# A change to a kernel

A Trainium2 kernel in raw Bass. Each change is traced through the code before it is run; then its result is given, and at the end why.

## The inputs

From the reference program:

~~~python
D_MODEL = 1024
BATCH = 1
SEQ = 512
DEPTH = 1
CHUNK = 64
D_MIX = D_MODEL
GM_GROUPS = 8
GM_GROUP_DIM = 64
GM_WIDTH = GM_GROUPS * GM_GROUP_DIM
GM_BLOCK = 128
DN_HEADS = 4
DN_HEAD_DIM = 128
DN_WIDTH = DN_HEADS * DN_HEAD_DIM
DN_CONV = 4
D_IN = 2 * GM_WIDTH + 4 * DN_WIDTH + 2 * DN_HEADS
D_FF = 2816
EPS = 1e-6
N_META = 16
BLOCK = 128
PAD = BLOCK - N_META
HEAD_DIM = 64
SB_HEADS = 8
SB_WIDTH = SB_HEADS * HEAD_DIM
SWA_Q_HEADS = 16
SWA_KV_HEADS = 2
SWA_GROUP = SWA_Q_HEADS // SWA_KV_HEADS
SWA_WIDTH = SWA_Q_HEADS * HEAD_DIM
SWA_KV_WIDTH = SWA_KV_HEADS * HEAD_DIM
WINDOW = 128
ROPE_THETA = 10000.0
RMS_EPS = 1e-6
SPLITS = (SB_WIDTH, SB_WIDTH, SB_WIDTH, SWA_WIDTH, SWA_KV_WIDTH, SWA_KV_WIDTH, SB_WIDTH, SWA_WIDTH, D_MODEL, D_MODEL)
IN_COLS = sum(SPLITS)
_drawn_inputs = setup_inputs
def setup_inputs(seed=0):
    out = dict(first_inputs(seed))
    for name, value in second_inputs(seed + 1).items():
        if name != "x":
            out[name + "_2"] = value
    return out
def setup_inputs(seed=0):
    import zlib
    import numpy as np
    out = dict(_drawn_inputs(seed))
    spreads = {}
    factors = {'gm_ln_g': 3.445,
     'gm_ln_b': 8.0,
     'dn_norm': 3.304,
     'ffn2_norm': 3.352,
     'norm_gain_2': 8.0,
     'attn_sinks_2': 8.0,
     'final_norm_gain_2': 2.702}
    for name, (base, spread) in spreads.items():
        noise = np.random.default_rng([zlib.crc32(name.encode()), seed]).standard_normal(out[name].shape)
        drawn = base * np.exp(spread * noise) if base else spread * noise
        out[name] = __import__('jax').numpy.asarray(drawn.astype(out[name].dtype))
    for name, factor in factors.items():
        out[name] = (out[name] * factor).astype(out[name].dtype)
    return out
~~~

## The kernel

This version passes the check below. Parts that the changes do not touch are left out, as marked.

~~~python
from contextlib import ExitStack
import numpy as np
import concourse.bass as bass
from concourse import mybir
P = 128
F32 = mybir.dt.float32
F32R = mybir.dt.float32r
ALU = mybir.AluOpType
ACT = mybir.ActivationFunctionType
AX_X = mybir.AxisListType.X
T = 512
D = 1024
KD = D // P
# ... lines 14 to 18 left out
META = 16
TM = META + T
CH = 64
NC = T // CH
H = 4
LEVELS = 6
GG = 8
HD = 64
NEG = -1e30
V_FFN1, V_MIX, V_FFN2, V_FIN1, V_N2, V_DN, V_CONV = 0, 8, 16, 24, 32, 40, 41
# ... lines 29 to 31 left out
N_MIX = N_FFN1 + 3 * FP
MIX_SLABS = (4, 5, 6, 7, 8, 9, 2, 3, 0, 1, 10, 11)
N_OUT1 = N_MIX + len(MIX_SLABS)
N_FFN2 = N_OUT1 + 4
# ... lines 36 to 40 left out
def constants():
# ... lines 42 to 44 left out
    ones = np.ones((P, P))
    base = [np.eye(P), ones, np.full((P, 8), 1e-6)]
    neg = lambda keep: np.where(keep, 0.0, NEG)
    mix = [same & (i <= j), same, (i // CH == 0) * ones, (i // CH == 1) * ones, neg(same & (i <= j)), neg(same & (j < i))]
# ... lines 49 to 51 left out
    att = [np.ones((P, 384)), j < i, neg(j < i), prev, own, (np.arange(T)[None, :] % META != META - 1) * np.ones((P, T))]
    half = HD // 2
    rot = np.zeros((P, P))
    for m in range(P):
        if m % HD < half:
# ... lines 57 to 60 left out
    for g in range(2):
        dup = np.zeros((P, P))
        for m in range(P):
            dup[g * HD + m % HD, m] = 1.0
# ... lines 65 to 70 left out
def program(nc, a, out):
    with ExitStack() as ctx:
        sem = lambda name: ctx.enter_context(nc.semaphore(name))
        cursor = [(nc.sbuf_base + 31) // 32 * 32]
        def sb(name, shape, dt=F32):
            t = nc.alloc_sbuf_tensor_at(name, shape, dt, offset=cursor[0])
            cursor[0] += (4 * int(np.prod(shape[1:])) + 31) // 32 * 32
            return t
# ... lines 79 to 85 left out
        ident, ones, epsc = base_c[:, 0:P], base_c[:, P:2 * P], base_c[:, 2 * P:2 * P + 1]
        rows_at = cursor[0]
        rows = sb("rows", [P, P])
        cols = sb("cols", [P, P])
# ... lines 90 to 94 left out
        sq = sb("sq", [P, 2, T])
        smalls_at = cursor[0]
        sumsq = sb("sumsq", [P, TM])
        gs = sb("gs", [P, 2, T])
# ... lines 99 to 101 left out
        sums2 = gs[:, 0]
# ... lines 103 to 128 left out
        vb = sb("vb", [P, H, T])
        kb_at = cursor[0]
        kb = sb("kb", [P, H, T])
        kd = sb("kd", [P, H, T])
        Z = sb("Z", [P, H, T])
# ... lines 134 to 140 left out
        zT = sb("zT", [P, 4, T])
# ... lines 142 to 163 left out
        yh = lambda k: ya_hi[:, k] if k < 4 else yb_hi[:, k - 4]
        yl = lambda k: ya_lo0[:] if k < 1 else ya_lo1[:, k - 1] if k < 4 else yb_lo[:, k - 4]
# ... lines 166 to 175 left out
        Qs = sb("Qs", [P, 4, T])
        Ks = sb("Ks", [P, 4, TM])
        Vs = sb("Vs", [P, TT, T])
        Vm = sb("Vm", [META, T])
        zs = sb("zs", [P, 12, T])
        qw_at = cursor[0]
        Qw = sb("Qw", [P, 8, T])
        Kw = sb("Kw", [P, 2, TM])
        Vw = sb("Vw", [P, TT, P])
# ... lines 185 to 190 stand in the diff
        dup_k = [ropec[:, (1 + 2 * g) * P:(2 + 2 * g) * P] for g in range(2)]
        rot_k = [ropec[:, (2 + 2 * g) * P:(3 + 2 * g) * P] for g in range(2)]
        cosT, sinT = ropec[:, 5 * P:5 * P + TM], ropec[:, 5 * P + TM:]
        kraw = sb("kraw", [P, TM])
        cursor[0] = work_at
# ... lines 196 to 202 stand in the diff
        cursor[0] = region
        g_lowt = sb("g_lowt", [P, 12, T])
        ost_at = region
        cursor[0] = qw_at
        g_hight = sb("g_hight", [P, 4, T])
        asb_hi = sb("asb_hi", [P, 4, T], F32R)
        asb_lo = sb("asb_lo", [P, 4, T], F32R)
        mg_lo = sb("mg_lo", [P, KD, T], F32R)
# ... lines 211 to 217 left out
        banks = [ctx.enter_context(nc.psum_tensor(f"bank{i}", [P, 512], F32)) for i in range(8)]
# ... lines 219 to 227 left out
        hi_done, split_done = sem("hi_done"), sem("split_done")
        eighths = sem("eighths")
        xT_mm, x_ready, cols_ready = sem("xT_mm"), sem("x_ready"), sem("cols_ready")
# ... lines 231 to 251 left out
        vn_mm, vn_done, su_mm, s_done, o_mm, f_ev, ya_mul = (
            sem(s) for s in ("vn_mm", "vn_done", "su_mm", "s_done", "o_mm", "f_ev", "ya_mul"))
        ob_done, ob_sq, ob_mm, ob_rn, ob_nrm, yb_done, y_hi, y_lo = (
            sem(s) for s in ("ob_done", "ob_sq", "ob_mm", "ob_rn", "ob_nrm", "yb_done", "y_hi", "y_lo"))
# ... lines 256 to 266 left out
        vw_mm, vg_done, kb_done = sem("vw_mm"), sem("vg_done"), sem("kb_done")
        pq_ev, pt_ev, th_done = sem("pq_ev"), sem("pt_ev"), sem("th_done")
# ... lines 269 to 271 left out
        def gain(q, d):
            at = (V_FFN1, V_MIX, V_FFN2, V_FG2)[q] + d
            return cols[:, at:at + 1]
# ... lines 275 to 278 left out
        vwf = gs[:].rearrange("p a b -> p (a b)")[:, 0:TM]
        w3 = lambda u: (gs[:, 0], gs[:, 1], hf[:, 0])[u % 3]
        block = ctx.enter_context(nc.Block())
        @block.sync
        def _(sp):
            def load(n, src, slot=None):
                slot = n % 2 if slot is None else slot
                if not isinstance(n, int) or n >= 2:
                    sp.wait_ge(split_done, n - 1)
# ... lines 288 to 329 left out
            columns(N_OUT1, a["w_out"][0], range(4))
# ... lines 331 to 349 left out
        def _(pool):
            parts = pool.alloc_register("high_parts")
            def split(n, slot, loads):
# ... lines 353 to 361 left out
                nc.gpsimd.tensor_tensor(w_lo[:, slot], raw[:, slot], w_hi[:, slot].bitcast(F32), ALU.subtract).then_inc(split_done, 1)
            pool.wait_ge(split_done, 1)
# ... lines 364 to 373 left out
            for h in range(H):
                e = (sq, hf)[h % 2]
# ... lines 376 to 379 left out
                nc.gpsimd.tensor_tensor(quarters(e[:, 0]), quarters(gs[:, 0]), over4(neg_incl), ALU.add).then_inc(arg_done, 1)
                nc.gpsimd.tensor_tensor(quarters(e[:, 1]), over4(neg_strict), quarters(gs[:, 0]), ALU.subtract).then_inc(arg_done, 1)
# ... lines 382 to 387 left out
            for t in range(TT):
                nc.gpsimd.tensor_scalar(vtok[:, t], vtok[:, t], mv[:, t, 0:1], rln[:, t:t + 1], ALU.subtract, ALU.mult).then_inc(ln_app, 1)
# ... lines 390 to 397 left out
        def _(act):
            A = nc.scalar.activation
            def high(q, d):
                act.wait_ge(x_ready, 8 * q + d + 1)
                nc.scalar.mul(xn_hi[:, d, META:TM], xT[:, d], gain(q, d)).then_inc(xhi_done, 1)
            def square(q, d):
                if 8 * q + d >= 2:
                    act.wait_ge(acc_done, 8 * q + d - 1)
                A(sq[:, d % 2], xT[:, d], ACT.Square).then_inc(sq_done, 1)
# ... lines 407 to 417 left out
            def ffn(base):
                def pair(i, guard):
                    for f in range(2):
                        act.wait_ge(f_gate, base + 2 * i + f + 1)
                        A(gs[:, f], gs[:, f], ACT.Silu).then_inc(f_silu, 1)
                    for f in range(2):
                        act.wait_ge(f_mul, base + 2 * i + f + 1)
                        dst = h_hi[:, bass.ds(2 * i + f, 1), :] if guard else h_hi[:, f:f + 1, :]
                        nc.scalar.copy(dst.rearrange("p a t -> p (a t)"), hf[:, f]).then_inc(f_hi, 1)
                pair(0, False)
                if base == 0:
                    act.wait_ge(meta_dve, 2)
                    nc.scalar.copy(xn_hi[:, :, 0:META], meta_f[:]).then_inc(meta_act, 1)
# ... lines 431 to 434 left out
            nc.scalar.copy(w_hi[:, 0], raw[:, 0]).then_inc(hi_done, 1)
            for name, r, n in (("mix_norm", V_MIX, 8), ("ffn2_norm", V_FFN2, 8), ("norm_gain_2", V_N2, 8), ("dn_norm", V_DN, 1)):
# ... lines 437 to 459 left out
            nc.scalar.copy(wba_hi[:, 0:KD * 8], wba[:].rearrange("p k c -> p (k c)")).then_inc(ba_split, 1)
            act.preload_act_table(ACT.Silu)
            for j in range(12):
                if j == 8:
# ... lines 464 to 480 left out
                    def l2_root(i):
# ... lines 482 to 484 left out
                        A(gs[:, i % 2], banks[4 + i % 2][:], ACT.Ln, bias=epsc).then_inc(l2rn, 1)
                        act.wait_ge(l2rn, 2 * i + 1)
                        A(gs[:, i % 2], gs[:, i % 2], ACT.Exp, scale=-0.5).then_inc(l2rn, 1)
                    for i in range(9):
                        if i < 8:
# ... lines 490 to 492 left out
                            A(sq[:, i % 2], qkv[:, i], ACT.Square).then_inc(l2sq, 1)
# ... lines 494 to 499 left out
            def gate_ev(j):
                t = j % 4
                act.wait_ge(eighths, 8 * (N_MIX + 6) + 4 * (j // 2) + 4)
                nc.scalar.mul(vtok[:, t, (j // 4) * SC:(j // 4 + 1) * SC], banks[(7, 0, 1, 7)[j // 2]][:, (j % 2) * SC:(j % 2 + 1) * SC],
                              rtok[:, t:t + 1]).then_inc(va_done, 1)
            for h in range(H):
# ... lines 506 to 511 left out
                nc.scalar.copy(gs[:, 0], banks[2][:]).then_inc(rs_done, 1)
# ... lines 513 to 515 left out
                A(gs[:, 1], gs[:, 0], ACT.Exp).then_inc(er_done, 1)
                for part, bias in ((0, s_ngc), (1, s_c[:, 0])):
                    act.wait_ge(arg_done, 2 * h + part + 1)
                    for p in range(4):
                        e = (sq, hf)[h % 2][:, part, p * P:(p + 1) * P]
                        A(e, e, ACT.Exp,
                          bias=bias[:, 4 * h + p:4 * h + p + 1]).then_inc(exp_done, 1)
                for j in ((0, 1), (2, 3), (), (4, 5, 6, 7))[h]:
                    gate_ev(j)
# ... lines 525 to 527 left out
            for g in range(2):
# ... lines 529 to 533 left out
                for level in range(1, LEVELS):
                    for hh in range(2):
# ... lines 536 to 539 left out
                        nc.scalar.copy(Pp[:, hh], banks[hh][:]).then_inc(pp_copy, 1)
            for h in range(H):
                act.wait_ge(nw_mm, h + 1)
                nc.scalar.mul(kb[:, h], banks[6 + h % 2][:], -1.0).then_inc(nw_done, 1)
            for c in range(NC):
                if c >= 4:
                    act.wait_ge(ya_mul, 4)
                    nc.scalar.copy(yh(c - 4), ya[:, c - 4]).then_inc(y_hi, 1)
                act.wait_ge(fz_ev, c + 1)
                if c < 4:
                    A(gs[:, c % 2], gs[:, c % 2], ACT.Gelu_apprx_tanh).then_inc(f_ev, 1)
# ... lines 551 to 577 stand in the diff
            root(3)
            act.wait_ge(r4_st, 2)
            A(gs[:, 1], gs[:, 1], ACT.Ln, bias=epsc, scale=1.0 / D).then_inc(r4_ln, 1)
            act.wait_ge(r4_ln, 1)
            A(gs[:, 1], gs[:, 1], ACT.Exp, scale=-0.5).then_inc(r4_ln, 1)
            act.wait_ge(rt_done, 2)
            for s in range(2):
                for t in range(TT):
                    if t % 2 == 0:
                        act.wait_ge(eighths, 8 * (N_P2 + 4 + s) + 2 * t + 4)
                    nc.scalar.mul(Vs[:, t, s * SC:(s + 1) * SC], banks[4 + t // 2][:, SC * (t % 2):SC * (t % 2) + SC], rtok[:, t:t + 1]).then_inc(pt_ev, 1)
                nc.scalar.copy(Vm[:, s * SC:(s + 1) * SC], banks[6][0:META, 0:SC]).then_inc(pt_ev, 1)
            act.wait_ge(vw_mm, 2)
            nc.scalar.copy(Vw[:].rearrange("p a b -> p (a b)"), banks[4][:]).then_inc(pt_ev, 1)
            nc.scalar.copy(Vwm[:], banks[6][0:META, 0:P]).then_inc(pt_ev, 1)
            act.preload_act_table_set("natural_log_exp_and_others")
            act.wait_ge(zm_mm, 1)
            A(sq[:, 0], banks[2][:], ACT.Abs).then_inc(am_st, 1)
            act.wait_ge(am_st, 1)
            A(sq[:, 0], sq[:, 0], ACT.Exp, scale=-1.0).then_inc(am_st, 1)
            act.wait_ge(am_st, 2)
            A(sq[:, 0], sq[:, 0], ACT.Ln, bias=1.0).then_inc(am_st, 1)
            act.wait_ge(gm_st, 1)
            for step in range(32 + 3):
                u = step
                if u < 32:
# ... lines 604 to 607 left out
                    A(sq[:, u % 2, 0:n], banks[u % 2][:, 0:n], ACT.Abs).then_inc(a_st, 1)
                    act.wait_ge(a_st, 3 * u + 1)
                    A(sq[:, u % 2, 0:n], sq[:, u % 2, 0:n], ACT.Exp, scale=-1.0).then_inc(a_st, 1)
                    act.wait_ge(a_st, 3 * u + 2)
                    A(sq[:, u % 2, 0:n], sq[:, u % 2, 0:n], ACT.Ln, bias=1.0).then_inc(a_st, 1)
# ... lines 613 to 622 left out
                if 0 <= u < 32:
# ... lines 624 to 627 left out
                    nc.scalar.copy(wT[:, u % 2, 0:n], banks[2 + u % 2][:, 0:n]).then_inc(e_done, 1)
                    if u % 4 == 3:
# ... lines 630 to 633 left out
                        nc.scalar.copy(wTm[:], banks[5][0:META, :]).then_inc(em_done, 1)
# ... lines 635 to 639 left out
            def tanh(m):
                act.wait_ge(f2_ev, 12 + m + 1)
                A(gt(m), gt(m), ACT.Tanh, scale=0.5).then_inc(th_done, 1)
            for step in range(32 + 3):
# ... lines 644 to 655 left out
                if 0 <= v < 32:
                    act.wait_ge(x2_mm, v + 1)
                    if v >= 2:
                        act.wait_ge(pv2_mm, v - 1)
                    if v % 4:
                        nc.scalar.copy(wT[:, v % 2, 0:256], banks[2 + v % 2][:, 0:256]).then_inc(e2_done, 1)
                        nc.scalar.copy(wT[:, v % 2, 256:512], banks[2 + v % 2][:, 256:512]).then_inc(e2_done, 1)
                    else:
                        w2 = wT[:, v % 2].rearrange("p (a b c) -> p a b c", a=2, b=2)
                        b2 = banks[2 + v % 2][:].rearrange("p (a b c) -> p a b c", a=2, b=2)
                        nc.scalar.copy(w2[:, :, 1], b2[:, :, 1]).then_inc(e2_done, 1)
# ... lines 667 to 678 stand in the diff
                nc.scalar.copy(xn_hi[:, j, META:TM], zs[:, 4 + j]).then_inc(a_hi, 1)
            act.wait_ge(a_lo, 12)
            for m in range(KD):
                act.wait_ge(mg_done, m + 1)
                nc.scalar.mul(mg_hi[:, m], gt(m), 0.5).then_inc(mghi_done, 1)
            for half in range(2):
                for t in range(TT):
                    act.wait_ge(eighths, 8 * (N_OUT2 + 2 * half + 1) + 2 * t + 2)
                    if half or t:
                        act.wait_ge(fsq_done, 4 * half + t)
                    A(sq[:, 0], banks[(4, 0)[half] + t][:], ACT.Square, accum_out=tiny[:, 2 * t + half:2 * t + half + 1]).then_inc(fsq_done, 1)
# ... lines 690 to 697 left out
        def _(dve):
            V = nc.vector
            def low(q, d):
                dve.wait_ge(xhi_done, 8 * q + d + 1)
                V.scalar_tensor_tensor(out=xn_lo[:, d, META:TM], in0=xT[:, d], scalar=gain(q, d), in1=xn_hi[:, d, META:TM].bitcast(F32),
                                       op0=ALU.mult, op1=ALU.subtract).then_inc(xlo_done, 1)
            def add_square(q, d):
                dve.wait_ge(sq_done, 8 * q + d + 1)
                if d == 0:
                    V.tensor_copy(sums, sq[:, 0]).then_inc(acc_done, 1)
# ... lines 708 to 718 stand in the diff
                    if d == 0:
                        V.tensor_copy(total, sq[:, i]).then_inc(acc_done, 1)
# ... lines 721 to 726 stand in the diff
            def ffn(base, n0, q):
                def pair(i, guard):
                    for f in range(2):
                        dve.wait_ge(eighths, 8 * (n0 + 2 * i) + 4 * f + 4)
                        if guard:
                            dve.wait_ge(f_mul, base + 2 * i + f - 1)
                        V.tensor_tensor(gs[:, f], banks[f][:], rstd[:], ALU.mult).then_inc(f_gate, 1)
                    for f in range(2):
                        dve.wait_ge(eighths, 8 * (n0 + 2 * i + 1) + 4 * f + 4)
# ... lines 736 to 740 left out
                        V.tensor_tensor(hf[:, f], hf[:, f], gs[:, f], ALU.mult).then_inc(f_mul, 1)
                    for f in range(2):
                        dve.wait_ge(f_mul, base + 2 * i + f + 1)
                        dve.wait_ge(f_hi, base + 2 * i + f + 1)
                        at = bass.ds(2 * i + f, 1) if guard else slice(f, f + 1)
                        V.tensor_tensor(h_lo[:, at, :].rearrange("p a t -> p (a t)"), hf[:, f],
                                        h_hi[:, at, :].bitcast(F32).rearrange("p a t -> p (a t)"), ALU.subtract).then_inc(f_lo, 1)
# ... lines 748 to 753 left out
                for d in range(KD + 1):
                    if d < KD:
                        dve.wait_ge(eighths, 8 * (n0 + 3 * FP - 1) + d + 1)
                        V.scalar_tensor_tensor(out=xT[:, d], in0=banks[(d + 4) % 8][:], scalar=0.5, in1=xT[:, d],
                                               op0=ALU.mult, op1=ALU.add).then_inc(x_ready, 1)
                    if d:
                        norm_step(q + 1, d - 1)
            dve.wait_ge(hi_done, 1)
            V.tensor_tensor(w_lo[:, 0], raw[:, 0], w_hi[:, 0].bitcast(F32), ALU.subtract).then_inc(split_done, 1)
            dve.wait_ge(xT_mm, 1)
            V.tensor_copy(cols[:, 0:KD], banks[7][:, 0:KD]).then_inc(cols_ready, 1)
            dve.wait_ge(cols_ready, 1)
            for d in range(KD + 1):
                if d < KD:
                    dve.wait_ge(xT_mm, d + 2)
                    V.tensor_copy(xT[:, d], banks[d][:]).then_inc(x_ready, 1)
                if d:
                    dve.wait_ge(x_ready, d)
                    low(0, d - 1)
            for d in range(KD):
                add_square(0, d)
            dve.wait_ge(meta_act, 3)
            V.tensor_scalar(meta_in[:], meta_in[:], tiny[0:META, 2:3], None, ALU.mult).then_inc(meta_dve, 1)
            def meta_split():
                dve.wait_ge(meta_mm, 1)
                V.tensor_copy(cols[:, KD:ROWS], banks[6][:, KD:ROWS]).then_inc(cols_ready, 1)
                dve.wait_ge(cols_ready, 2)
                V.tensor_tensor(cols[:, V_FG2:V_FG2 + KD], cols[:, V_FIN1:V_FIN1 + KD], cols[:, V_N2:V_N2 + KD], ALU.mult).then_inc(cols_ready, 1)
                V.tensor_tensor(meta_f[:], banks[5][:, 0:KD * META].rearrange("p (k m) -> p k m", k=KD),
                                cols[:, V_N2:V_N2 + KD].unsqueeze(2).to_broadcast([P, KD, META]), ALU.mult).then_inc(meta_dve, 1)
                dve.wait_ge(meta_act, 4)
                dve.wait_ge(meta_dve, 2)
                V.tensor_tensor(xn_lo[:, :, 0:META], meta_f[:], xn_hi[:, :, 0:META].bitcast(F32), ALU.subtract).then_inc(meta_dve, 1)
# ... lines 787 to 789 left out
            V.tensor_tensor(wba_lo[:, 0:KD * 8], wba[:].rearrange("p k c -> p (k c)"), wba_hi[:, 0:KD * 8].bitcast(F32), ALU.subtract).then_inc(ba_split, 1)
# ... lines 791 to 793 left out
            for j in range(12):
# ... lines 795 to 802 left out
                tap = lambda i: cols[:, V_CONV + 12 * i + j:V_CONV + 12 * i + j + 1]
# ... lines 804 to 820 left out
                if j == 7:
# ... lines 822 to 838 left out
                    V.tensor_tensor(s_kd, s_c[:, 1], s_c[:, 0], ALU.subtract).then_inc(dve_sm, 1)
                    dve.wait_ge(act_sm, 6)
                    V.tensor_tensor(s_be, s_beta, s_eg, ALU.mult).then_inc(dve_sm, 1)
                if j == 9:
                    for i in range(8):
                        dve.wait_ge(l2rn, 2 * i + 2)
                        V.scalar_tensor_tensor(out=qkv[:, i], in0=qkv[:, i], scalar=P ** -0.5 if i < 4 else 1.0, in1=gs[:, i % 2],
# ... lines 846 to 848 left out
            for h in range(H):
                at = slice(4 * h, 4 * h + 4)
                e = (sq, hf)[h % 2]
# ... lines 852 to 855 left out
                V.tensor_tensor(quarters(vb[:, h]), quarters(banks[6][:]), per_block(s_beta[:, at]), ALU.mult).then_inc(vb_done, 1)
# ... lines 857 to 860 left out
                V.tensor_tensor(qT(h), qT(h), gs[:, 1], ALU.mult).then_inc(qd_done, 1)
                dve.wait_ge(exp_done, 8 * h + 8)
                for p in range(4):
                    c = slice(p * P, (p + 1) * P)
# ... lines 865 to 867 left out
            for g in range(2):
                for hh in range(2):
# ... lines 870 to 875 left out
                    V.tensor_tensor(quarters(Tm[:, hh]), over4(ident), quarters(Mm[:, hh]), ALU.subtract).then_inc(t_init, 1)
                for hh in range(2):
                    h = 2 * g + hh
                    dve.wait_ge(z_mm0, h + 1)
                    V.tensor_tensor(quarters(Z[:, h]), over4(ident), quarters(banks[2 + hh][:]), ALU.subtract).then_inc(z_sub, 1)
                for level in range(LEVELS):
# ... lines 882 to 889 left out
                    for hh in range(2 if level else 0):
# ... lines 891 to 895 left out
                        V.tensor_tensor(Z[:, h], Z[:, h], banks[2 + hh][:], ALU.subtract).then_inc(z_sub, 1)
                        if level < LEVELS - 1:
                            V.tensor_tensor(Tm[:, hh], Tm[:, hh], banks[4 + hh][:], ALU.subtract).then_inc(t_sub, 1)
# ... lines 899 to 909 left out
            def ya_low(m):
                dve.wait_ge(y_hi, m + 1)
                V.tensor_tensor(yl(m), ya[:, m], yh(m).bitcast(F32), ALU.subtract).then_inc(y_lo, 1)
            for c in range(NC):
                r = slice(CH * (c % 2), CH * (c % 2) + CH)
                dve.wait_ge(vn_mm, c + 1)
                V.tensor_copy(vnew[r], banks[4][r]).then_inc(vn_done, 1)
                if c < NC - 1:
# ... lines 918 to 920 left out
                    else:
                        dve.wait_ge(s_done, c)
                        for h in range(H):
                            hc = slice(h * P, (h + 1) * P)
# ... lines 925 to 928 left out
                if 1 <= c <= 4:
                    dve.wait_ge(f_ev, c)
                    dve.wait_ge(ya_done, c)
                    V.tensor_tensor(ya[:, c - 1], ya[:, c - 1], gs[:, (c - 1) % 2], ALU.mult).then_inc(ya_mul, 1)
                if c > 4:
                    ya_low(c - 5)
                if c == NC - 1:
                    ya_low(3)
                    dve.wait_ge(o_mm, NC)
                    for h in range(H):
                        V.tensor_copy(vb[:, h], banks[h][:]).then_inc(ob_done, 1)
                dve.wait_ge(eighths, 8 * (N_MIX + 8) + 4 * c + 4)
# ... lines 941 to 957 stand in the diff
                    V.tensor_tensor(xT[:, m], xT[:, m], banks[m % 4][:], ALU.add).then_inc(x_ready, 1)
# ... lines 959 to 964 stand in the diff
            V.tensor_tensor(gs[:, 1], gs[:, 1], rstd[:], ALU.mult).then_inc(r4_st, 1)
            V.memset(factor[:, 0:META], 1.0).then_inc(f_done, 1)
            dve.wait_ge(r4_ln, 2)
            V.tensor_tensor(factor_t, rstd[:], gs[:, 1], ALU.mult).then_inc(f_done, 1)
            dve.wait_ge(f_done, 2)
            for j in range(4):
                dve.wait_ge(eighths, 8 * N_P2 + 4 * j + 4)
                V.scalar_tensor_tensor(out=Qs[:, j], in0=banks[j][:], scalar=0.125, in1=factor_t, op0=ALU.mult, op1=ALU.mult).then_inc(pq_ev, 1)
                if j == 0:
                    token_factor(2)
            for j in range(6):
                dst = Ks[:, j] if j < 4 else kraw[:] if j == 4 else vwf
                dve.wait_ge(eighths, 8 * (N_P2 + 2) + 4 * j + 4 if j < 4 else 8 * (N_P2 + 6) + 4 * (j - 4) + 4)
                if j == 4:
                    dve.wait_ge(sq_done, 40)
                    for d in range(KD):
                        V.scalar_tensor_tensor(out=xT[:, d], in0=xT[:, d], scalar=cols[:, V_FIN1 + d:V_FIN1 + d + 1], in1=rstd[:],
                                               op0=ALU.mult, op1=ALU.mult).then_inc(x_ready, 1)
                    dve.wait_ge(att_in, 32)
                for half in range(2):
                    hc = slice(264 * half, 264 * half + 264)
                    V.tensor_tensor(dst[:, hc], banks[2 * (j % 2) + half][:, 0:264], factor[:, hc], ALU.mult).then_inc(pq_ev, 1)
            def rope_k(g):
# ... lines 988 to 991 left out
                for half in range(2):
                    hc = slice(264 * half, 264 * half + 264)
                    V.tensor_tensor(hf[:, half, 0:264], banks[(5, 7)[half]][:, 0:264], sinT[:, hc], ALU.mult).then_inc(kr_st, 1)
                    V.tensor_tensor(Kw[:, g, hc], banks[2 + half][:, 0:264], cosT[:, hc], ALU.mult).then_inc(kr_st, 1)
                for half in range(2):
                    hc = slice(264 * half, 264 * half + 264)
                    dve.wait_ge(kr_st, 4 * g + 2 * half + 2)
                    V.tensor_tensor(Kw[:, g, hc], Kw[:, g, hc], hf[:, half, 0:264], ALU.add).then_inc(kr_done, 1)
            def q_ev(j):
                dve.wait_ge(eighths, 8 * (N_P2 + 7) + 4 * j + 4)
                if j >= 2:
                    dve.wait_ge(rot_mm, j - 1)
                    dve.wait_ge(rp_st, 2 * (j - 1))
# ... lines 1005 to 1010 stand in the diff
                if j < 7:
                    q_ev(j + 1)
                dve.wait_ge(rot_mm, j + 1)
                dve.wait_ge(pq_ev, 16 + j + 1)
                if j < 2:
                    dve.wait_ge(kr_done, 2 + 2 * j)
                else:
                    dve.wait_ge(rope_done, j - 1)
                V.tensor_tensor(hf[:, j % 2], banks[(6, 4)[j % 2]][:], sinT[:, META:], ALU.mult).then_inc(rp_st, 1)
                V.tensor_tensor(Qw[:, j], gs[:, j % 2], cosT[:, META:], ALU.mult).then_inc(rp_st, 1)
                dve.wait_ge(rp_st, 2 * j + 2)
                V.tensor_tensor(Qw[:, j], Qw[:, j], hf[:, j % 2], ALU.add).then_inc(rope_done, 1)
                if j == 0:
                    rope_k(1)
# ... lines 1025 to 1036 stand in the diff
            dve.wait_ge(gm_st, 1)
            V.tensor_tensor_scan(gs[:, 0, ::-1], meta_mask[:, ::-1], hf[:, 0, ::-1], 0.0, ALU.mult, ALU.add).then_inc(gm_st, 1)
            dve.wait_ge(gm_st, 2)
            V.tensor_tensor(argm[:], banks[2][:], gs[:, 0], ALU.subtract).then_inc(gm_st, 1)
            dve.wait_ge(gm_st, 3)
            for u in range(32 + 4):
                if u < 32:
                    n = (u % 4 + 1) * P
                    bank = banks[u % 2]
# ... lines 1046 to 1048 left out
                    V.scalar_tensor_tensor(out=hf[:, 1, 0:n], in0=bank[:, 0:n], scalar=0.0, in1=sq[:, u % 2, 0:n], op0=ALU.max, op1=ALU.add).then_inc(d_st, 1)
# ... lines 1050 to 1057 left out
                    V.tensor_tensor(w, bank[:, 0:n], w, ALU.subtract).then_inc(d_st, 1)
                    dve.wait_ge(d_st, 4 * u + 4)
                    V.tensor_tensor(w[:, n - P:n], w[:, n - P:n], neg_diag, ALU.add).then_inc(g_done, 1)
                    if u % 4 == 3:
# ... lines 1062 to 1064 left out
                        V.tensor_tensor(wm[:, h % 2].rearrange("p (a b) -> p a b", a=4), argm[:].rearrange("p (j t h m) -> p j h t m", j=4, t=4, h=2)[:, h // 2, h % 2],
                                        ctok[:, 4 * h:4 * h + 4].unsqueeze(2).to_broadcast([P, 4, META]), ALU.subtract).then_inc(tm_done, 1)
                if u < 32 and (3 * u + 3) // 8 > 3 * u // 8:
                    gate_ev(3 * u // 8)
# ... lines 1069 to 1077 left out
            for step in range(32 + 4):
                v = step
                if v < 32:
# ... lines 1081 to 1099 left out
                    V.tensor_tensor(tiny[:, c + 4:c + 6], tiny[:, c + 2:c + 4], tiny[:, 32 + 2 * j:34 + 2 * j], ALU.subtract).then_inc(s2_done, 1)
# ... lines 1101 to 1112 left out
                    for i in range(2):
                        ins = V.tensor_scalar(s2[:, i, o:], s2[:, i, o:], tiny[:, 26 + i:27 + i], None, ALU.mult)
                    ins.then_inc(pn_done, 1)
                if step < 32 and (3 * step + 3) // 8 > 3 * step // 8:
                    if step < 3:
                        dve.wait_ge(bz_done, 4)
                    gate_ev(12 + 3 * step // 8)
                if step >= 7 and step % 4 == 3:
                    j = (step - 7) // 4
# ... lines 1122 to 1132 stand in the diff
                V.tensor_tensor(xn_lo[:, j, META:TM], zs[:, 4 + j], xn_hi[:, j, META:TM].bitcast(F32), ALU.subtract).then_inc(a_lo, 1)
            dve.wait_ge(th_done, 16)
            for half in range(2):
                for m in range(4 * half, 4 * half + 4):
                    dve.wait_ge(eighths, 8 * (N_BR + 3 * half) + 2 * (m % 4) + 2)
                    V.scalar_tensor_tensor(out=gt(m), in0=gt(m), scalar=1.0, in1=banks[m % 2][:], op0=ALU.add, op1=ALU.mult).then_inc(sb_ev, 1)
                for m in range(4 * half, 4 * half + 4):
                    dve.wait_ge(eighths, 8 * (N_BR + 3 * half + 1) + 4 * (m % 4) + 4)
                    if m >= 2:
# ... lines 1142 to 1148 left out
                    V.scalar_tensor_tensor(out=mg_lo[:, m], in0=gt(m), scalar=0.5, in1=mg_hi[:, m].bitcast(F32), op0=ALU.mult, op1=ALU.subtract).then_inc(mglo_done, 1)
            dve.wait_ge(gain_done, 16)
            for t in range(TT):
# ... lines 1152 to 1154 left out
                for half in range(2):
                    c = slice(512 * half, 512 * half + 512)
# ... lines 1157 to 1159 left out
        def _(pe):
# ... lines 1161 to 1165 left out
            def feature_steps(n, f, k0, k1, bank):
                slot = n % 2
                if k0 == 0 and f == 0:
                    pe.wait_ge(split_done, n + 1)
# ... lines 1170 to 1174 left out
            def stat(q):
                pe.wait_ge(acc_done, 8 * q + 8 if q < 3 else 40)
                ins = mm1(banks[4][:], ones, sums, start=True, stop=True)
                if q == 3:
                    ins = mm1(banks[5][:], ones, sums2, start=True, stop=True)
                ins.then_inc(stat_mm, 1)
            def token_factor(from_):
                for t in range(TT):
                    ins = mm1(banks[7][:, t:t + 1], from_[:, t * P:(t + 1) * P], ident[:, 0:1], start=True, stop=True)
# ... lines 1184 to 1190 stand in the diff
                        c = k * SC + f * P
                        ins = three(banks[f][:], w_hi[:, n % 2, c:c + P], w_lo[:, n % 2, c:c + P], xn_hi[:, k, META:TM], xn_lo[:, k, META:TM],
# ... lines 1193 to 1199 stand in the diff
                        slot = (n0 + part) % 2
                        pe.wait_ge(split_done, n0 + 2 * i + part + 1)
                        if first and part == 0:
                            first_tiles(q, n0)
                            continue
                        for f in range(2):
                            if first:
                                pe.wait_ge(x_ready, 8 * q + 5 + 2 * part + f)
                            else:
# ... lines 1209 to 1221 left out
                def down(m, slot, first, last):
                    pe.wait_ge(split_done, n1 + m + 1)
                    pe.wait_ge(f_lo, base + 2 * m + 2)
                    for d in range(KD):
# ... lines 1226 to 1228 left out
                        for kk in range(2):
                            c = kk * D + d * P
                            at = slice(2 * m + kk, 2 * m + kk + 1) if isinstance(m, int) else bass.ds(2 * m + kk, 1)
# ... lines 1232 to 1266 left out
            def lengths(i0):
                for i in range(i0, min(i0 + 2, 8)):
# ... lines 1269 to 1273 left out
                    mm1(banks[4 + i % 2][:], ones, sq[:, i % 2], start=True, stop=True).then_inc(l2mm, 1)
            for j in range(12):
# ... lines 1276 to 1282 left out
                else:
                    pe.wait_ge(x_ready, 8 + 5 + j)
# ... lines 1285 to 1304 left out
                if j == 3:
                    pe.wait_ge(ba_split, 4)
                    for k in range(KD):
                        c = slice(8 * k, 8 * k + P)
# ... lines 1309 to 1315 left out
            def token_tile(n, t, bank, c0):
                c = slice(META + t * P, META + (t + 1) * P)
                for k in range(KD):
                    w = slice(k * SC, (k + 1) * SC)
# ... lines 1320 to 1325 left out
            def gate_tile(j):
                n, t = N_MIX + 6 + j // 4, j % 4
                if t == 0:
                    pe.wait_ge(split_done, n + 1)
# ... lines 1330 to 1334 left out
            pair = [slice(p * P, (p + 1) * P) for p in range(4)]
# ... lines 1336 to 1339 left out
            for h in range(H):
# ... lines 1341 to 1404 left out
            for h in range(H):
# ... lines 1406 to 1414 left out
            for m in range(4):
                for t in range(TT):
                    for half in range(2):
                        r = slice(CH * half, CH * half + CH)
# ... lines 1419 to 1421 left out
            for c in range(NC):
                p, r = c // 2, slice(CH * (c % 2), CH * (c % 2) + CH)
                cc = slice(c * CH, (c + 1) * CH)
# ... lines 1425 to 1429 left out
                for h in range(H):
                    hc = slice(h * P, (h + 1) * P)
                    ins = mm1(banks[4][:, hc], Z[:, h, p * P:(p + 1) * P], vb[:, h, p * P:(p + 1) * P], start=True, stop=c == 0)
# ... lines 1433 to 1435 left out
                if c:
                    for h in range(H):
# ... lines 1438 to 1445 left out
                if c < NC - 1:
                    for h in range(H):
                        ins = mm1(banks[5][:, h * P:(h + 1) * P], kd[r, h, p * P:(p + 1) * P], vnew[r, h * P:(h + 1) * P], start=True, stop=True)
                    ins.then_inc(su_mm, 1)
                for h in range(H):
                    ins = mm1(banks[h][:, cc], vnew[r, h * P:(h + 1) * P], atT(h)[r, cc], start=c == 0, stop=True)
                ins.then_inc(o_mm, 1)
                feature_steps(n, f, 4, KD, banks[6 + c % 2])
            def out_steps(m, k0, k1):
                n, f = N_OUT1 + m // 2, m % 2
                for k in range(k0, k1):
                    if m == 0:
                        pe.wait_ge(y_lo, k + 1)
                    c = k * SC + f * P
# ... lines 1460 to 1474 stand in the diff
                if m % 2 == 0:
                    pe.wait_ge(split_done, N_OUT1 + m // 2 + 1)
                pe.wait_ge(x_ready, 16 + m - 3)
                out_steps(m, 0, KD)
            ffn(2 * FP, N_FFN2, 2)
            for j in range(4):
                if j < 2:
                    if j == 0:
                        first_tiles(3, N_P2)
# ... lines 1484 to 1489 stand in the diff
                for half in range(2):
                    hc = slice(264 * half, 264 * half + 264)
                    for k in range(KD):
                        c = k * SC + f * P
                        ins = three(banks[b + half][:, 0:264], w_hi[:, n % 2, c:c + P], w_lo[:, n % 2, c:c + P], xn_hi[:, k, hc], xn_lo[:, k, hc], k == 0, k == KD - 1)
                        if half and k % 2:
                            ins.then_inc(eighths, 1)
            def value_tile(n, t, o, f0, width, incs):
                c = slice(0, P) if t is None else slice(META + t * P, META + (t + 1) * P)
                for k in range(KD):
                    w = slice(k * SC + f0, k * SC + f0 + width)
# ... lines 1501 to 1505 left out
            for j in range(4):
                n = N_P2 + 2 + j // 2
                if j % 2 == 0:
                    pe.wait_ge(split_done, n + 1)
                pe.wait_ge(pq_ev, (2, 4, 6, 8)[j])
                key_tile(n, j % 2, 2 * (j % 2))
            for s in range(2):
                n = N_P2 + 4 + s
                pe.wait_ge(split_done, n + 1)
# ... lines 1515 to 1520 left out
            pe.wait_ge(split_done, n + 1)
            pe.wait_ge(pq_ev, 10)
            key_tile(n, 0, 0)
            pe.wait_ge(pt_ev, 10)
            pe.wait_ge(pq_ev, 12)
# ... lines 1526 to 1536 left out
            def rotate_q(j):
                pe.wait_ge(pq_ev, 16 + j + 1)
# ... lines 1539 to 1542 left out
                mm1(banks[(6, 4)[j % 2]][:], rot_q, gs[:, j % 2], start=True, stop=True).then_inc(rot_mm, 1)
            pe.wait_ge(pq_ev, 16)
# ... lines 1545 to 1547 left out
            for j in range(8):
                if j >= 2:
                    pe.wait_ge(pq_ev, 16 + j - 1)
# ... lines 1551 to 1569 left out
            pe.wait_ge(kb_done, 3)
            for i in range(4 * TT):
                j, t, c = i // TT, i % TT, i * 2 * META
                ins = mm1(banks[2][:, c:c + 2 * META], Qs[:, j, t * P:(t + 1) * P], kblk[:, j], start=True, stop=True)
            ins.then_inc(zm_mm, 1)
            for step in range(32 + 3):
                u = step
                if u < 32:
                    h, t = u // 4, u % 4
                    r, j, n = slice(HD * (h % 2), HD * (h % 2) + HD), h // 2, (t + 1) * P
                    if u >= 2:
                        pe.wait_ge(g_done, u - 1)
                    else:
                        pe.wait_ge(pq_ev, 24)
                    mm1(banks[u % 2][:, 0:n], Qs[r, j, t * P:(t + 1) * P], Ks[r, j, META:META + n], start=True, stop=True).then_inc(z_mm, 1)
# ... lines 1585 to 1604 left out
                if 0 <= u < 32:
                    h, t = u // 4, u % 4
                    r, hc = slice(HD * (h % 2), HD * (h % 2) + HD), slice(HD * h, HD * h + HD)
# ... lines 1608 to 1622 left out
            for step in range(32 + 3):
                v = step
                if v < 32:
# ... lines 1626 to 1630 left out
                    for i in range(2):
                        r = slice(HD * i, HD * i + HD)
                        keys = slice(0, META + P) if t == 0 else slice(META + (t - 1) * P, META + (t + 1) * P)
# ... lines 1634 to 1658 left out
                if 0 <= v < 32:
# ... lines 1660 to 1666 left out
                    vc = slice(HD * (j // 4), HD * (j // 4) + HD)
                    for i in range(2):
                        o = banks[4 + j % 2][HD * i:HD * i + HD, t * P:(t + 1) * P]
# ... lines 1670 to 1679 left out
            for half in range(2):
                n = N_BR + 3 * half
                pe.wait_ge(split_done, n + 1)
# ... lines 1683 to 1701 left out
            pe.wait_ge(x_ready, 40)
            for s in range(4):
                n = N_OUT2 + s
                pe.wait_ge(split_done, n + 1)
                for t in range(TT):
                    o, c = out_bank(s, t), slice(t * P, (t + 1) * P)
                    for i in range(2):
                        mm1(o[:, i * P:(i + 1) * P], xT[:, 2 * s + i, c], ident, start=s % 2 == 0 and i == 0, stop=False, skip_group_check=True)
                    for k in range(KD):
                        if s == 0 and t == 0:
                            pe.wait_ge(mglo_done, k + 1)
                        w = slice(k * SC, (k + 1) * SC)
# ... lines 1714 to 1737 left out
~~~

## The check

Each version is built for the chip and then run in the instruction-level simulator with its race detector on. The run must end, and the outputs must be finite and agree with the reference within bounds. A version can fail by a data race, a semaphore race, a deadlock, NaN or inf, wrong values, a read of memory that it has not written, or a refusal by the build. The simulator fills memory that was never written with NaN and refuses most reads of bytes that still belong to an earlier tile.

## Change 1, to the kernel above

~~~diff
--- before.py
+++ after.py
@@ -185,6 +185,7 @@
         Vwm = sb("Vwm", [META, P])
         attm = sb("attm", [P, 1408])
         scan_mask, neg_diag, win_mask, meta_mask = attm[:, 0:512], attm[:, 512:640], attm[:, 640:896], attm[:, 896:1408]
+        kblk = sb("kblk", [P, 4, 2 * META])
         work_at = cursor[0]
         ropec = sb("ropec", [P, 5 * P + 2 * TM])
         rot_q = ropec[:, 0:P]
@@ -196,7 +197,6 @@
         wT = sb("wT", [P, 2, T])
         argm = sb("argm", [P, T])
         ctok = sb("ctok", [P, 32])
-        kblk = sb("kblk", [P, 4, 2 * META])
         wm = sb("wm", [P, 2, HD])
         wTm = sb("wTm", [META, T])
         assert cursor[0] <= nc.sbuf_usable_end
@@ -551,27 +551,29 @@
                 else:
                     A(zT[:, c - 4], zT[:, c - 4], ACT.Silu).then_inc(f_ev, 1)
             act.preload_act_table_set("natural_log_exp_and_others")
-            for h in range(H + 1):
+            for h in range(H + 2):
                 if h < H:
                     act.wait_ge(ob_done, h + 1)
                     if h >= 2:
                         act.wait_ge(ob_mm, h - 1)
                     A(sq[:, h % 2], vb[:, h], ACT.Square).then_inc(ob_sq, 1)
-                if h:
-                    e = h - 1
+                e = h - 1
+                if 0 <= e < H:
                     act.wait_ge(ob_mm, e + 1)
                     if e >= 2:
                         act.wait_ge(ob_nrm, e - 1)
                     A(gs[:, e % 2], banks[4 + e % 2][:], ACT.Ln, bias=epsc, scale=1.0 / P).then_inc(ob_rn, 1)
                     act.wait_ge(ob_rn, 2 * e + 1)
                     A(gs[:, e % 2], gs[:, e % 2], ACT.Exp, scale=-0.5).then_inc(ob_rn, 1)
-            for h in range(H):
-                act.wait_ge(yb_done, h + 1)
-                nc.scalar.copy(yh(4 + h), vb[:, h]).then_inc(y_hi, 1)
+                e = h - 2
+                if e >= 0:
+                    act.wait_ge(yb_done, e + 1)
+                    nc.scalar.copy(yh(4 + e), vb[:, e]).then_inc(y_hi, 1)
             norm(2)
             ffn(2 * FP)
             for d in range(KD):
                 high(3, d)
+            for d in range(KD):
                 act.wait_ge(acc_done, 24 + 2 * d)
                 A(sq[:, 0], xT[:, d], ACT.Square).then_inc(sq_done, 1)
                 A(sq[:, 1], xT[:, d], ACT.Square, scale=cols[:, V_FIN1 + d:V_FIN1 + d + 1]).then_inc(sq_done, 1)
@@ -667,12 +669,12 @@
                         nc.scalar.copy(w2[0:META, :, 0], b2[0:META, :, 0]).then_inc(e2_done, 1)
                 if step < 32 and (3 * step + 3) // 8 > 3 * step // 8:
                     tanh(3 * step // 8)
-            for m in range(12, 16):
-                tanh(m)
             act.wait_ge(pv2_mm, 32)
             for j in range(4):
                 act.wait_ge(bz_done, j + 1)
                 nc.scalar.copy(asb_hi[:, j], zs[:, j]).then_inc(a_hi, 1)
+            for m in range(12, 16):
+                tanh(m)
             act.wait_ge(eighths, 8 * N_BR)
             for j in range(8):
                 act.wait_ge(o2_done, j + 1)
@@ -708,11 +710,7 @@
                 else:
                     dve.wait_ge(acc_done, 8 * q + d)
                     V.tensor_tensor(sums, sums, sq[:, d % 2], ALU.add).then_inc(acc_done, 1)
-            def norm_step(q, d):
-                dve.wait_ge(x_ready, 8 * q + d + 1)
-                low(q, d)
-                if q < 3:
-                    return add_square(q, d)
+            def add_squares(d):
                 for i, total in enumerate((sums, sums2)):
                     n = 24 + 2 * d + i
                     dve.wait_ge(sq_done, n + 1)
@@ -721,6 +719,11 @@
                     else:
                         dve.wait_ge(acc_done, n - 1)
                         V.tensor_tensor(total, total, sq[:, i], ALU.add).then_inc(acc_done, 1)
+            def norm_step(q, d):
+                dve.wait_ge(x_ready, 8 * q + d + 1)
+                low(q, d)
+                if q < 3:
+                    add_square(q, d)
             def token_factor(n):
                 dve.wait_ge(rt_mm, n)
                 V.tensor_copy(rtok[:], banks[7][:, 0:TT]).then_inc(rt_done, 1)
@@ -941,17 +944,19 @@
                 if 2 <= c < 4:
                     dve.wait_ge(ya_mul, c - 1)
                 V.tensor_tensor(gs[:, c % 2] if c < 4 else zT[:, c - 4], banks[6 + c % 2][:], rstd[:], ALU.mult).then_inc(fz_ev, 1)
-            for h in range(H):
-                dve.wait_ge(ob_rn, 2 * h + 2)
-                V.scalar_tensor_tensor(out=vb[:, h], in0=vb[:, h], scalar=cols[:, V_DN:V_DN + 1], in1=gs[:, h % 2],
-                                       op0=ALU.mult, op1=ALU.mult).then_inc(ob_nrm, 1)
-                dve.wait_ge(ob_nrm, h + 1)
-                dve.wait_ge(f_ev, 4 + h + 1)
-                V.tensor_tensor(vb[:, h], vb[:, h], zT[:, h], ALU.mult).then_inc(yb_done, 1)
-            for h in range(H):
-                dve.wait_ge(y_hi, 4 + h + 1)
-                dve.wait_ge(yb_done, h + 1)
-                V.tensor_tensor(yl(4 + h), vb[:, h], yh(4 + h).bitcast(F32), ALU.subtract).then_inc(y_lo, 1)
+            for h in range(H + 1):
+                if h < H:
+                    dve.wait_ge(ob_rn, 2 * h + 2)
+                    V.scalar_tensor_tensor(out=vb[:, h], in0=vb[:, h], scalar=cols[:, V_DN:V_DN + 1], in1=gs[:, h % 2],
+                                           op0=ALU.mult, op1=ALU.mult).then_inc(ob_nrm, 1)
+                    dve.wait_ge(ob_nrm, h + 1)
+                    dve.wait_ge(f_ev, 4 + h + 1)
+                    V.tensor_tensor(vb[:, h], vb[:, h], zT[:, h], ALU.mult).then_inc(yb_done, 1)
+                e = h - 1
+                if e >= 0:
+                    dve.wait_ge(y_hi, 4 + e + 1)
+                    dve.wait_ge(yb_done, e + 1)
+                    V.tensor_tensor(yl(4 + e), vb[:, e], yh(4 + e).bitcast(F32), ALU.subtract).then_inc(y_lo, 1)
             for m in range(KD + 1):
                 if m < KD:
                     dve.wait_ge(eighths, 8 * N_OUT1 + 4 * m + 4)
@@ -959,6 +964,8 @@
                 if m:
                     norm_step(2, m - 1)
             ffn(2 * FP, N_FFN2, 2)
+            for d in range(KD):
+                add_squares(d)
             dve.wait_ge(rstd_done, 4)
             V.tensor_tensor(gs[:, 1], banks[5][:], rstd[:], ALU.mult).then_inc(r4_st, 1)
             dve.wait_ge(r4_st, 1)
@@ -1005,6 +1012,12 @@
                 else:
                     dve.wait_ge(vw_mm, 2)
                 V.scalar_tensor_tensor(out=gs[:, j % 2], in0=banks[j % 2][:], scalar=0.125, in1=factor_t, op0=ALU.mult, op1=ALU.mult).then_inc(pq_ev, 1)
+            V.memset(kblk[:], 0.0).then_inc(kb_done, 1)
+            dve.wait_ge(kb_done, 1)
+            dve.wait_ge(pq_ev, 12)
+            for half in range(2):
+                r = slice(HD * half, HD * half + HD)
+                V.tensor_copy(kblk[r, :, META * half:META * half + META], Ks[r, :, 0:META]).then_inc(kb_done, 1)
             rope_k(0)
             q_ev(0)
             for j in range(8):
@@ -1025,12 +1038,6 @@
             def gate_ev(t):
                 dve.wait_ge(eighths, 8 * (N_P2 + 11) + 4 * t + 4)
                 V.tensor_tensor(zs[:, t] if t < 12 else gt(t - 12), banks[6 + t % 2][:], factor_t, ALU.mult).then_inc(f2_ev, 1)
-            V.memset(kblk[:], 0.0).then_inc(kb_done, 1)
-            dve.wait_ge(kb_done, 1)
-            dve.wait_ge(pq_ev, 12)
-            for half in range(2):
-                r = slice(HD * half, HD * half + HD)
-                V.tensor_copy(kblk[r, :, META * half:META * half + META], Ks[r, :, 0:META]).then_inc(kb_done, 1)
             dve.wait_ge(am_st, 3)
             dve.wait_ge(rope_done, 8)
             V.scalar_tensor_tensor(out=hf[:, 0], in0=banks[2][:], scalar=0.0, in1=sq[:, 0], op0=ALU.max, op1=ALU.add).then_inc(gm_st, 1)
@@ -1122,11 +1129,11 @@
                     dve.wait_ge(pv2_mm, 4 * j + 4)
                     dve.wait_ge(zsilu, 5 + j)
                     V.tensor_tensor(zs[:, 4 + j], zs[:, 4 + j], banks[4 + j % 2][:], ALU.mult).then_inc(o2_done, 1)
-            for t in range(24, 28):
-                gate_ev(t)
             for j in range(4):
                 dve.wait_ge(a_hi, j + 1)
                 V.tensor_tensor(asb_lo[:, j], zs[:, j], asb_hi[:, j].bitcast(F32), ALU.subtract).then_inc(a_lo, 1)
+            for t in range(24, 28):
+                gate_ev(t)
             for j in range(8):
                 dve.wait_ge(a_hi, 4 + j + 1)
                 dve.wait_ge(o2_done, j + 1)
@@ -1184,7 +1191,7 @@
                 ins.then_inc(rt_mm, 1)
             def first_tiles(q, n):
                 pe.wait_ge(split_done, n + 1)
-                pe.wait_ge(x_ready, 8 * q + 6)
+                pe.wait_ge(x_ready, 8 * q + 6 if q else 2)
                 for k in range(KD):
                     pe.wait_ge(xlo_done, 8 * q + k + 1)
                     for f in range(2):
@@ -1193,7 +1200,8 @@
                                     k == 0, k == KD - 1)
                         if k == KD - 1:
                             ins.then_inc(eighths, 4)
-                stat(q)
+                if q < 3:
+                    stat(q)
             def ffn(base, n0, q):
                 def pair(i, first):
                     for part, freed in ((0, f_gate), (1, f_up)):
@@ -1460,15 +1468,16 @@
                     ins = three(banks[m % 4][:], w_hi[:, n % 2, c:c + P], w_lo[:, n % 2, c:c + P], yh(k), yl(k), k == 0, k == KD - 1)
                 if k1 == KD:
                     ins.then_inc(eighths, 4)
-            for h in range(H):
-                if h % 2 == 0:
-                    pe.wait_ge(split_done, N_OUT1 + h // 2 + 1)
-                pe.wait_ge(ob_done, h + 1)
-                out_steps(h, 0, 4)
-                pe.wait_ge(ob_sq, h + 1)
-                if h >= 2:
-                    pe.wait_ge(ob_rn, 2 * h - 3)
-                mm1(banks[4 + h % 2][:], ones, sq[:, h % 2], start=True, stop=True).then_inc(ob_mm, 1)
+            for m in range(4):
+                if m % 2 == 0:
+                    pe.wait_ge(split_done, N_OUT1 + m // 2 + 1)
+                pe.wait_ge(ob_done, m + 1)
+                out_steps(m, 0, 4)
+                for h in ((0, 1), (2, 3), (), ())[m]:
+                    pe.wait_ge(ob_sq, h + 1)
+                    if h >= 2:
+                        pe.wait_ge(ob_rn, 2 * h - 3)
+                    mm1(banks[4 + h % 2][:], ones, sq[:, h % 2], start=True, stop=True).then_inc(ob_mm, 1)
             for m in range(4):
                 out_steps(m, 4, KD)
             for m in range(4, KD):
@@ -1484,6 +1493,8 @@
                     continue
                 pe.wait_ge(x_ready, 24 + 5 + j)
                 feature_steps(N_P2 + j // 2, j % 2, 0, KD, banks[j])
+                if j == 2:
+                    stat(3)
             pe.wait_ge(f_done, 2)
             token_factor(factor_t)
             def key_tile(n, f, b):
~~~

### Trace

**1. Hunks in order.**
- `kblk` (512 B per partition) moves from the work area to before `work_at`.
- ACT output-norm loop becomes `range(H + 2)`, with the `yh(4 + e)` copies folded in (`ob_*`, `yb_done`, `y_hi`, `gs`, `sq`).
- ACT `high(3, d)` runs for all d, then the squares (`acc_done`, `sq_done`).
- ACT `tanh(12..15)` goes after the `asb_hi` copies.
- DVE `add_squares` is split from `norm_step` and runs after `ffn`.
- DVE `vb`/`yl` loops merge into `range(H + 1)`.
- DVE `kblk` fill moves ahead of `rope_k(0)` (`kb_done`, `pq_ev`).
- DVE `asb_lo` goes ahead of `gate_ev(24..27)`.
- PE `first_tiles` waits for `x_ready` 2 when q is 0, and skips `stat(3)`.
- PE `ob_mm` matmuls become two per m for m = 0, 1 (banks 4, 5).
- PE `stat(3)` moves behind tile j = 2.

**2. Space and overlays.** From the old `work_at`, the second layout was 4096+2048+128+512+512+2048 = 9344 B; now it is 512+8832 = 9344 B, so the assert sees the same number. The `ropec`/`kraw` layout ends at 512+6784+2112 = 9408 B, 64 B further. `mg_lo` ends 40960 B after `qw_at`, while `kraw` ends at 28800+9408 = 38208 B, so space is not exceeded. Inside the work area `wm` now falls on the end of `sinT`, and `wTm` on `kraw`. `wm` is written by DVE after its own rope work. `wTm` is copied from bank 5 after PE work that follows the `kraw` matmuls.

**3. Output norm: can the three engines block?** ACT h=2 does Square(2) (`ob_done` 3, `ob_mm` 1), Ln/Exp for e=1 (`ob_mm` 2, giving `ob_rn` 3 and 4), then copy 0, which needs `yb_done` 1. DVE h=0 needs `ob_rn` 2, already given at ACT h=1. DVE h=1 needs `ob_rn` 4, then `yl(4)` needs `y_hi` 5, which is copy 0 after the four `ya` copies.
Last trips: DVE h=3 needs `ob_rn` 8, produced at ACT h=4 before copy 2. DVE h=4 needs `y_hi` 8, from ACT h=5 on `yb_done` 4. No cycle.

**4. PE side of the same part.** At m=0, h=0 and 1 need `ob_sq` 1 and 2. At m=1, h=2 needs `ob_rn` 1 (Ln 0 has read bank 4) and h=3 needs `ob_rn` 3 (Ln 1 has read bank 5). Square(3) stands after copy 0, which depends on DVE h=0 and not on PE m=2. `out_steps(m, 0, 4)` writes bank m under `ob_done` m+1. `gs` reuse keeps `ob_nrm, e - 1`. The place of `yb_hi` is left out; at m=0 k≥4 the `y_lo` waits order the reads.

**5. The fourth norm.** Square d waits `acc_done` 24+2d, so both earlier `sq` slots are consumed; `add_squares(d)` waits `sq_done` 25+2d and 26+2d. Each sum waits `acc_done` n-1, its own previous increment: for d=3, i=0, n=30 and `sums` was incremented as number 29. The total is 40, which `stat(3)` awaits. `sums2 = gs[:, 0]` is written after DVE's own last FFN multiply. PE j=2 needs `x_ready` 31 and no statistic; banks 4 and 5 were evacuated at d=0 and 1. DVE's wait for `rstd_done` 4 therefore comes after increments that can all be reached.

**6. `x_ready` 2 at q=0.** The tiles write banks 0 and 1, freed by the first two `V.tensor_copy(xT[:, d], banks[d])`. Does `stat(0)` then overwrite bank 4 too early? The k=7 wait is `xlo_done` 8, and `low(0, 7)` follows `dve.wait_ge(x_ready, 8)`, which covers it.

**7. The `asb` and gate swap.** Could `asb_lo` wait for `a_hi`, that for `pv2_mm` 32, and PE for `f2_ev` above 24? At step 35 DVE already passes `dve.wait_ge(pv2_mm, 4 * j + 4)` with j=7, that is 32, before the tail gates in the old order also. PE therefore reaches 32 without them. `asb_hi` covers `Qw[:, 4:8]` and `asb_lo` covers `Kw`, `Vw` and part of `scan_mask`; `pv2_mm` 32 stands behind the PE reads. PE issued tiles 24 to 27 in the old order with no `a_lo` yet given, so it does not need one.

**8. `kblk` fill.** `pq_ev` 12 is four queries plus eight key halves, so `Ks[:, 0:4]` is complete; partitions 0 and 64 start input and output alike. The memset is awaited by `kb_done` 1. The new bytes no longer touch `ropec`. DVE has passed `att_in` 32, and these bytes formerly belonged to `ropec`.

**9. What did late `kb_done` also order?** PE waits `kb_done` 3, then writes bank 2 for `zm_mm`. Formerly that followed every rope read by DVE; now it comes before `rope_k(0)`, which reads `banks[2 + half]`. DVE's old fill came after its wait for `rot_mm` 8, so PE's `rotate_q(7)` precedes PE's `kb_done` wait. `rotate_q(7)` waits `pq_ev` 24, from `q_ev(7)` at DVE j=6. DVE had awaited `kr_done` 4 at j=1, after the bank 2 reads of `rope_k(1)`. Bank 2 closes. Banks 0 and 1 are under `pq_ev` 24 for u<2.

**10. Bank 6 after the same change.** At j=6 DVE issues `q_ev(7)` before it reads bank 6 in `V.tensor_tensor(hf[:, j % 2], banks[(6, 4)[j % 2]][:], ...)`, so `pq_ev` 24 does not cover that read. `gate_ev(0)` later reads bank 6 from a PE tile that may begin at step 0. Whether that tile waits for `rope_done`, `rp_st` or similar stands in lines 1585 to 1604 or 1551 to 1569, left out. Bank 4 is safer: the PV matmuls follow `e_done`, and ACT waits `gm_st` 1, behind `rope_done` 8. Bank 6 stays open, and no printed line shows a fault.

**11. Weighing.** No deadlock, stale count or bad overlay follows from the printed lines. The riskiest new access is the early `zm_mm` write of bank 2, closed by `pe.wait_ge(pq_ev, 16 + j + 1)` at j=7 together with `dve.wait_ge(kr_done, 2 + 2 * j)`. The remaining risk is a data race on bank 6 if the first gate tile leaned on `kb_done`. The forecast is a pass, with that race as the main alternative.

Verdict before the run: it passes the check (chance of passing: 66 in 100).

### Result

The version passed the check.

## Why change 1 passed

A near version read memory that it had not written, or went out of bounds:

~~~text
RuntimeError: Attempt to read data for sbuf tensor ropec_116 (id: 73) accessed memory that's potentially conflicting with
  - kblk_121 (line 76, 
~~~

From that version to this one:

~~~diff
--- before.py
+++ after.py
@@ -186,4 +186,5 @@
         attm = sb("attm", [P, 1408])
         scan_mask, neg_diag, win_mask, meta_mask = attm[:, 0:512], attm[:, 512:640], attm[:, 640:896], attm[:, 896:1408]
+        kblk = sb("kblk", [P, 4, 2 * META])
         work_at = cursor[0]
         ropec = sb("ropec", [P, 5 * P + 2 * TM])
@@ -197,5 +198,4 @@
         argm = sb("argm", [P, T])
         ctok = sb("ctok", [P, 32])
-        kblk = sb("kblk", [P, 4, 2 * META])
         wm = sb("wm", [P, 2, HD])
         wTm = sb("wTm", [META, T])
~~~

The easiest place to break is the early fill of `kblk`. `V.memset(kblk[:], 0.0)` and the two `V.tensor_copy(kblk[...])` now stand before `rope_k(0)`, so `ropec` must still be whole.

In the near version `kblk` follows `wT`, `argm` and `ctok` from `work_at`: 4096 + 2048 + 128 = 6272, so it holds bytes 6272 to 6784. `ropec` is 640 + 1056 = 1696 floats, or 6784 bytes, from the same `work_at`. The overlap is the last 128 columns of `sinT`, its columns 400 to 527. The fill overwrites them before `rope_k(0)` with `half` 1 and the queries' `sinT[:, META:]` read them.

The message names this pair: a read of `ropec` conflicting with `kblk`. Which read tripped first is likely that of `rope_k(0)`; the message does not say.

The passing version allocates `kblk = sb("kblk", [P, 4, 2 * META])` before `work_at = cursor[0]`, so its 512 bytes end where `ropec` begins. Before the change the overlap was harmless, because the fill stood after the query rotation loop, the last printed reader of `sinT`.

The rule, from the code and the message: bytes of an overlay may be rewritten only after the last read of what the old tensor holds there.

The trace in hindsight. The decisive step is 8: "The new bytes no longer touch `ropec`", resting on step 2's layout. Recounting gives the same numbers: 9344, 9408 and 38208 bytes, `pq_ev` 12 and 24, `acc_done` 40. 

The trace did not work out that the old `kblk` slot was bytes 6272 to 6784, the end of `sinT`, and step 11 ranked the bank 2 write as riskiest instead; the near run points to the `kblk` overlap.

Step 10 rested on left-out lines. The run met no race on bank 6, which closes that doubt for the simulator; a chip run is not run. Step 4's `yb_hi` place also rested on left-out lines, and the pass shows no conflict there.

To carry over. When a fill of an overlaid SBUF tensor is moved earlier, work out its byte range and every tensor sharing it, and check that the last reads of what those tensors already hold there come before the new place of the fill, or that the tensor has been given bytes of its own.
